# A change to a kernel

A Trainium2 kernel in raw Bass. Each change is traced through the code before it is run; then its result is given, and at the end why.

## The inputs

From the reference program:

~~~python
D_MODEL = 1024
BATCH = 1
SEQ = 256
DEPTH = 2
GRID_W = 64
CTX_LEN = 256
MLA_HEADS = 8
QK_NOPE = 64
QK_ROPE = 32
V_HEAD = 64
Q_LORA = 384
KV_LORA = 256
CONV_CH = 256
CONV_WIDTH = 31
SC_CH = 256
SC_WIDTH = 3
N_BRANCH = 3
D_FF = int(math.ceil(8 * D_MODEL / 3 / 256)) * 256
N_MOD = 6
ROPE_THETA = 10000.0
EPS = 1e-6
Q_BLOCK = 128
Q_A_END = Q_LORA
KV_A_END = Q_A_END + KV_LORA + QK_ROPE
GLU_END = KV_A_END + 2 * CONV_CH
SC_END = GLU_END + 3 * SC_CH
GATE_END = SC_END + N_BRANCH * D_MODEL
IN_COLS = GATE_END
kernel_name = 'hybrid_mla_conformer_shortconv_dit'
_drawn_inputs = setup_inputs
def setup_inputs(seed: int = 0) -> dict:
    key = jax.random.key(seed)
    ks = iter(jax.random.split(key, 32))
    def nrm(shape, scale):
        return jax.random.normal(next(ks), shape, jnp.float32) * scale
    def gain(shape):
        return 1.0 + nrm(shape, 0.02)
    return {
        'x': nrm((BATCH, SEQ, D_MODEL), 1.0),
        'c': nrm((BATCH, D_MODEL), 1.0),
        'ctx': nrm((BATCH, CTX_LEN, D_MODEL), 1.0),
        'c_ctx': nrm((D_MODEL,), 1.0),
        'w_mod': nrm((DEPTH, D_MODEL, N_MOD * D_MODEL), 0.5 * D_MODEL ** -0.5),
        'b_mod': nrm((DEPTH, N_MOD * D_MODEL), 0.01),
        'ln1_g': gain((DEPTH, D_MODEL)),
        'w_in': nrm((DEPTH, D_MODEL, IN_COLS), D_MODEL ** -0.5),
        'q_a_norm_g': gain((DEPTH, Q_LORA)),
        'w_q_b': nrm((DEPTH, Q_LORA, MLA_HEADS * (QK_NOPE + QK_ROPE)), Q_LORA ** -0.5),
        'kv_a_norm_g': gain((DEPTH, KV_LORA)),
        'w_kv_b': nrm((DEPTH, KV_LORA, MLA_HEADS * (QK_NOPE + V_HEAD)), KV_LORA ** -0.5),
        'w_mla_o': nrm((DEPTH, MLA_HEADS * V_HEAD, D_MODEL), (MLA_HEADS * V_HEAD) ** -0.5),
        'conv_dw': nrm((DEPTH, CONV_WIDTH, CONV_CH), CONV_WIDTH ** -0.5),
        'conv_dw_b': nrm((DEPTH, CONV_CH), 0.01),
        'conv_ln_g': gain((DEPTH, CONV_CH)),
        'conv_ln_b': nrm((DEPTH, CONV_CH), 0.01),
        'w_conv_o': nrm((DEPTH, CONV_CH, D_MODEL), CONV_CH ** -0.5),
        'sc_dw': nrm((DEPTH, SC_WIDTH, SC_CH), SC_WIDTH ** -0.5),
        'w_sc_o': nrm((DEPTH, SC_CH, D_MODEL), SC_CH ** -0.5),
        'w_o': nrm((DEPTH, D_MODEL, D_MODEL), D_MODEL ** -0.5),
        'ln2_g': gain((DEPTH, D_MODEL)),
        'w_ff1': nrm((DEPTH, D_MODEL, D_FF), D_MODEL ** -0.5),
        'w_ff3': nrm((DEPTH, D_MODEL, D_FF), D_MODEL ** -0.5),
        'w_ff2': nrm((DEPTH, D_FF, D_MODEL), D_FF ** -0.5),
        'final_g': gain((D_MODEL,)),
    }
def setup_inputs(seed=0):
    import zlib
    import numpy as np
    out = dict(_drawn_inputs(seed))
    spreads = {}
    factors = {'ctx': 4.631,
     'b_mod': 3.288,
     'ln1_g': 5.147,
     'q_a_norm_g': 27.337,
     'w_q_b': 2.718,
     'kv_a_norm_g': 26.359,
     'conv_dw_b': 64.0,
     'conv_ln_g': 200.0,
     'conv_ln_b': 200.0,
     'ln2_g': 21.222,
     'final_g': 23.082}
    for name, (base, spread) in spreads.items():
        noise = np.random.default_rng([zlib.crc32(name.encode()), seed]).standard_normal(out[name].shape)
        drawn = base * np.exp(spread * noise) if base else spread * noise
        out[name] = __import__('jax').numpy.asarray(drawn.astype(out[name].dtype))
    for name, factor in factors.items():
        out[name] = (out[name] * factor).astype(out[name].dtype)
    return out
~~~

## The kernel

This version passes the check below. Parts that the changes do not touch are left out, as marked.

~~~python
import math
from contextlib import ExitStack, contextmanager
import concourse.bass as bass
from concourse import mybir
D = 1024
SEQ = 256
DEPTH = 2
HEADS, NOPE, ROPE, VH = 8, 64, 32, 64
QL, KVL = 384, 256
CH = 256
TAPS, SC_TAPS = 31, 3
FF = 2816
GRID_W = 64
EPS = 1e-6
P = 128
DT = D // P
T = 2 * SEQ
# ... lines 18 to 21 left out
GATE0 = SC0 + 3 * CH
SCALE = (NOPE + ROPE) ** -0.5
CW = P
SLOTS = 4
SLOT = DT * CW
NMOD = 6
# ... lines 28 to 34 stand in the diff
ROWS = SCW + 2 * SC_TAPS
N_VEC = 9 + 1
FING, CVEC = 0, 8
# ... lines 38 to 42 left out
FF_GROUPS = [8, 8, 6]
HEAD_KINDS = ["keys", "queries", "values"]
AHEAD = 3
# ... lines 46 to 55 left out
class Tally:
    def __init__(self):
        self.n, self.var, self.step = 0, None, 0
    def now(self):
        return self.n if self.var is None else self.var * self.step + self.n
    def next(self):
        self.n += 1
        return self.now()
@contextmanager
def turns(eng, times, steps):
    before = [(t, t.n, k) for t, k in steps]
    with eng.Fori(0, times) as i:
        for t, _, k in before:
# ... lines 69 to 72 left out
        t.n, t.var, t.step = n + k * times, None, 0
class Tile:
    def __init__(self, bank, done, before, drained):
        self.bank, self.done, self.before, self.drained = bank, done, before, drained
class Place:
    def __init__(self):
        self.chunk, self.tiles, self.operand, self.unit, self.duo, self.square, self.added, self.heads, self.gates, self.mod = (Tally() for _ in range(10))
        self.turn = self.layers = 0
        self.uses = [Tally() for _ in range(4)]
        self.ring = 0
        self.z = 0
        self.split_by_slot = False
    def tile(self):
        b = self.ring % 4
        self.ring += 1
        before = self.uses[b].now()
        return Tile(b, self.tiles.next(), before, self.uses[b].next())
    @contextmanager
    def loop(self, eng, times, chunks=0, tiles=0, operands=0, units=0, duos=0, squares=0, heads=0, gates=0, mods=0, extra=()):
        self.ring = 0
        steps = [(self.chunk, chunks), (self.tiles, tiles), (self.operand, operands),
                 (self.unit, units), (self.duo, duos), (self.square, squares), (self.heads, heads), (self.gates, gates), (self.mod, mods), *extra]
        steps += [(u, (tiles - b + 3) // 4 if tiles > b else 0) for b, u in enumerate(self.uses)]
        assert times > 1 and chunks % SLOTS == 0
        with turns(eng, times, steps) as i:
            yield i
        self.ring = 0
def build(nc, x, c, ctx_in, c_ctx, w_mod, b_mod, ln1_g, w_in, q_a_norm_g, w_q_b, kv_a_norm_g,
# ... lines 101 to 105 left out
    with stack:
        def sb(name, shape, dt=F32):
            return stack.enter_context(nc.sbuf_tensor(name, shape, dt))
        def sem(name):
            return stack.enter_context(nc.semaphore(name))
# ... lines 111 to 116 left out
        G = sb("G", [P, DT, T])
        Uhi = sb("Uhi", [P, 9, T], F32R)
        Ulo = sb("Ulo", [P, 9, T], F32R)
        QT, CT0, AT0, CO0, SO0 = 0, 3, 5, 0, 2
        ATT = sb("ATT", [P, 7 * T])
# ... lines 122 to 125 left out
        PR = sb("PR", [P, 2, T])
        KR = PR[NOPE:NOPE + ROPE, 0, :]
        PAD = TAPS // 2
        U = sb("U", [P, 2, 2, SEQ + 2 * PAD])
        ACC = sb("ACC", [P, 2, T])
        C = sb("C", [P, 2, 2, SEQ + 2])
        BG = sb("BG", [P, 2, T])
        V = sb("V", [P, 4, HEADS * VH])
        SQ, TG = V[:, 0:2, :], V[:, 2:4, :]
        SUM = sb("SUM", [P, T])
        ROOT = sb("ROOT", [P, T])
        RSTD = sb("RSTD", [P, T])
        Z = sb("Z", [P, 2, T])
# ... lines 139 to 144 stand in the diff
        CTH = sb("CTH", [P, 16])
        CS = sb("CS", [P, 2, DT])
        CV = sb("CV", [P, DT, 32])
        WARM = sb("WARM", [P, 8])
        NM = sb("NM", [P, 2])
# ... lines 150 to 167 stand in the diff
        PT = stack.enter_context(nc.psum_tensor("probsT", [P, T], F32))
        PV = stack.enter_context(nc.psum_tensor("attended", [P, T], F32))
# ... lines 170 to 176 left out
        slot_free = sem("slot_free")
        hi_done = sem("hi_done")
        lo_done = [sem(f"lo_done{b}") for b in range(SLOTS)]
        mod_in = [sem(f"mod_in{b}") for b in range(MSLOTS)]
        first_in = [[sem(f"first_in{p}{e}") for e in range(2)] for p in range(PARTS)]
# ... lines 182 to 187 stand in the diff
        tile_done = sem("tile_done")
        drained = [sem(f"drained{b}") for b in range(4)]
# ... lines 190 to 206 left out
        pool_step = sem("pool_step")
# ... lines 208 to 213 left out
        cond_done = sem("cond_done")
# ... lines 215 to 218 left out
        def parts(kind, slot):
# ... lines 220 to 222 left out
            if kind == "keys":
                raw = Wraw[:, slot, 0:4 * P].rearrange("p (k h e d) -> p k h e d", k=2, h=2, e=2)
# ... lines 225 to 230 left out
            src = Wraw[:, slot, 0:groups * raw_w].rearrange("p (g n) -> p g n", g=groups)
            dst = [w[:, slot, 0:groups * packed_w].rearrange("p (g n) -> p g n", g=groups) for w in (Whi, Wlo)]
# ... lines 233 to 261 left out
        NS = [2, 1]
        half = [slice(s * SEQ, (s + 1) * SEQ) for s in range(2)]
# ... lines 264 to 270 left out
        def _(sp):
# ... lines 272 to 275 left out
            def load(w, row0, k, col, width):
                slot, n = at.chunk.n % SLOTS, at.chunk.n
                if at.chunk.var is not None:
                    sp.wait_ge(lo_done[slot], at.chunk.var * (at.chunk.step // SLOTS) + n // SLOTS)
                    sp.sem_inc(slot_free, 1)
                elif n >= SLOTS:
                    sp.wait_ge(lo_done[slot], n // SLOTS)
                sp.dma_start(Wraw[:, slot, 0:k * width].rearrange("p (k n) -> p k n", k=k),
                             w[row0:row0 + k * P, bass.ds(col, width)].rearrange(
                                 "(k p) n -> p k n", p=P)).then_inc(raw_in[slot], 16)
# ... lines 286 to 300 stand in the diff
                load(w_in[l], 0, DT, cols[n], ROPE if cols[n] == ROPE0 else CW)
            sp.dma_start(G[:, 0:4, :].rearrange("p (t h) n -> p t (h n)", t=2),
                         x[0].rearrange("(t p) d -> p t d", p=P)).then_inc(x_in, 16)
            sp.dma_start(G[:, 4:8, :].rearrange("p (t h) n -> p t (h n)", t=2),
# ... lines 305 to 318 left out
            for part in range(PARTS):
                if part == 2:
                    sp.wait_ge(sq_done, DT)
# ... lines 322 to 329 left out
            for l in range(DEPTH):
                wi = w_in[l]
# ... lines 332 to 364 left out
                    gate(PAIRS - 1, j)
                for j in range(4):
# ... lines 367 to 399 stand in the diff
                            down(i)
                    g0 += n
            for h in range(2):
                for j in range(2):
                    sp.wait_ge(out_ready, 2 * h + j + 1)
                    sp.dma_start(out[0, j * P:(j + 1) * P, h * T:(h + 1) * T],
                                 X[:, 2 * h + j, :]).then_inc(stored, 16)
            sp.wait_ge(stored, 64)
        @block.gpsimd
        def _(pool):
            at = Place()
            step = Tally()
            def mark(ins):
                ins.then_inc(pool_step, 1)
                return step.next()
# ... lines 415 to 423 stand in the diff
                v = mark(pool.memset(SUM[:, :], 0.0))
                pool.wait_ge(pool_step, v)
            def add_square(n):
# ... lines 427 to 430 left out
                pool.tensor_tensor(SUM[:, 0:n], SUM[:, 0:n], SQ[:, slot, 0:n], ALU.add).then_inc(sq_summed, 1)
                at.square.next()
                at.added.next()
            def look(kind="plain"):
                split_lo(pool, 0, at, kind)
# ... lines 436 to 442 left out
            pool.memset(U[:, :, :, :].rearrange("p a b c -> p (a b c)"), 0.0).then_inc(padded, 1)
# ... lines 444 to 502 left out
        def _(act):
            at = Place()
            def look(kind="plain"):
                split_hi(act, at, kind)
            def copy_out(dst, n=T, func=ACT.Copy, scale=1.0, m=P):
                t = at.tile()
                act.wait_ge(tile_done, t.done)
                act.activation(dst, banks[t.bank][0:m, 0:n], func, scale=scale).then_inc(drained[t.bank], 1)
                return t
            def square(src, n, i, count):
# ... lines 513 to 517 left out
                act.activation(SQ[:, slot, 0:n], src, ACT.Square).then_inc(sq_done, 1)
                at.square.next()
            def root(n, width):
                t = at.tile()
                act.wait_ge(tile_done, t.done)
                act.activation(ROOT[:, 0:n], banks[t.bank][:, 0:n], ACT.Sqrt, bias=EPS,
                               scale=1.0 / width).then_inc(root_done, 1)
            warmed = iter(range(8))
            def load_sqrt():
                w = next(warmed)
# ... lines 528 to 535 stand in the diff
                    act.wait_ge(mod_cols, at.turn)
                act.activation(ROW[:, 0:n], S[0][:, 0:n], ACT.Copy).then_inc(mod_rows, 1)
                at.turn += 1
            def operand(dst, src, z=True, scale=1.0):
# ... lines 540 to 542 left out
                act.activation(dst, src, ACT.Copy, scale=scale).then_inc(op_hi, 1)
# ... lines 544 to 571 left out
            for l in range(DEPTH):
# ... lines 573 to 705 left out
                outs = []
                def group(first_done=None):
                    before = outs[-2:]
                    for j in range(2):
                        look(next(nxt))
                        if before:
                            act.wait_ge(drained[before[j].bank], before[j].drained)
                        copy_out(TG[:, j, 0:TQ], TQ, ACT.Tanh, 0.5)
                        if j == 0 and first_done:
                            first_done()
                    for j in range(2):
                        look(next(nxt))
                        outs.append(at.tile())
# ... lines 719 to 739 left out
                act.wait_ge(tile_done, at.tiles.now() - 2)
                for k in range(DT):
                    t = outs[DT + k]
                    act.wait_ge(drained[t.bank], t.drained)
                    operand(Hhi[:, k, 0:TQ], G[:, k, 0:TQ], z=False, scale=0.5)
                def residual_squares(m):
# ... lines 746 to 757 stand in the diff
                for g, n in enumerate(FF_GROUPS):
                    last = g == len(FF_GROUPS) - 1
                    with at.loop(act, n // 2, chunks=4, tiles=4, operands=2) as i:
                        for j in range(2):
                            look()
                            t = at.tile()
                            act.wait_ge(tile_done, t.done)
                            act.activation(TG[:, j, 0:TQ], banks[t.bank][:, 0:TQ], ACT.Tanh,
                                           scale=0.5).then_inc(gate_tanh, 1)
                        for j in range(2):
                            look()
                            t = at.tile()
                            act.wait_ge(drained[t.bank], t.drained)
# ... lines 771 to 778 stand in the diff
                        for j in range(8):
                            if j < DT - AHEAD:
                                look()
                            residual_squares(j)
                    else:
                        if last:
                            at.ring = 0
                            for j in range(8):
                                if j == 6:
# ... lines 788 to 793 stand in the diff
                                for j in range(4):
                                    look()
                                    at.tile()
                root(SEQ if l == DEPTH - 1 else T, D)
            act.wait_ge(fin_z, DT)
            for h in range(2):
                for j in range(2):
                    t = at.tile()
                    act.wait_ge(tile_done, t.done)
                    act.activation(X[:, 2 * h + j, :], banks[t.bank][:, :], ACT.Copy).then_inc(out_ready, 1)
        @block.vector
        def _(dve):
            at = Place()
            step = Tally()
            add, mult, sub = ALU.add, ALU.mult, ALU.subtract
            def mark(ins):
                ins.then_inc(dve_step, 1)
                return step.next()
            def after_all():
                dve.wait_ge(dve_step, step.now())
            def settle():
                after_all()
                if at.operand.n:
                    dve.wait_ge(op_lo, at.operand.now())
            def look(kind="plain"):
                split_lo(dve, 1, at, kind)
            def full():
                t = at.tile()
                dve.wait_ge(tile_done, t.done)
# ... lines 823 to 825 left out
            def mod_add_part(part):
                at.turn += 1
                dve.wait_ge(mod_cols, at.turn)
                here = slice(part * PART, (part + 1) * PART)
                for s in range(2):
                    last = dve.tensor_tensor(
# ... lines 832 to 837 stand in the diff
                dve.wait_ge(mod_cols, at.turn)
                first = turn * TURN
                for s in range(2):
                    last = dve.tensor_tensor(
                        MOD[:, l, first:first + TURN, s].rearrange("p (j c) -> p c j", c=4),
                        PT[:, :].rearrange("p (c j r) -> p c j r", c=4, j=4)[:, :, :, s],
                        PAR[:, 2, first + l * NMOD * DT:first + l * NMOD * DT + TURN].rearrange("p (j c) -> p c j", c=4), add)
                last.then_inc(mod_done, 1)
# ... lines 846 to 851 left out
            def low(dst, src, hi, scale=None, shift=None):
                dve.wait_ge(op_hi, at.operand.now() + 1)
                if scale is not None:
                    ins = [dve.scalar_tensor_tensor(dst, src, scale, hi.bitcast(F32), mult, sub)]
                elif shift is not None:
                    ins = [dve.scalar_tensor_tensor(dst[:, h], src[:, h], b, hi[:, h].bitcast(F32), add, sub)
                           for h, b in shift]
                else:
                    ins = [dve.tensor_tensor(dst, src, hi.bitcast(F32), sub)]
# ... lines 861 to 882 left out
            def normed(l, n, tiles, raw0, to, gain):
                def low_part(k):
                    low(Ulo[:, to + k, 0:n], Z[:, k % 2, 0:n], Uhi[:, to + k, 0:n])
                for k in range(tiles):
                    settle()
                    dve.scalar_tensor_tensor(Z[:, k % 2, 0:n], G[:, raw0 + k, 0:n],
                                             PAR[:, l, gain + k:gain + k + 1], RSTD[:, 0:n],
                                             mult, mult).then_inc(z_done, 1)
# ... lines 891 to 893 left out
            def keep_raw(k, n):
                t = full()
                dve.wait_ge(sq_done, at.square.next())
                dve.tensor_copy(G[:, k, 0:n], banks[t.bank][:, 0:n]).then_inc(drained[t.bank], 1)
            t = full()
            dve.tensor_copy(PAR[:, 3, 0:CVEC + 2 * DT], banks[t.bank][:, 0:CVEC + 2 * DT]).then_inc(
                drained[t.bank], 1)
            dve.wait_ge(cond_tanh, 1)
            CSf = CS[:, :, :].rearrange("p s k -> p (s k)")
            mark(dve.scalar_tensor_tensor(CSf, CTH[:, :], 1.0, PAR[:, 3, CVEC:CVEC + 2 * DT], add, mult))
# ... lines 904 to 909 stand in the diff
                at.square.next()
            through(t)
            t = full()
            for b, n in enumerate((ROWS, ROWS, 2 * NMOD * DT)):
# ... lines 914 to 924 left out
            for l in range(DEPTH):
# ... lines 926 to 966 left out
                tanh_g.append(at.tile())
# ... lines 968 to 1088 left out
                def attended(m):
                    t = full()
                    dve.scalar_tensor_tensor(G[:, m, 0:TQ], G[:, m, 0:TQ], 1.0, banks[t.bank][:, 0:TQ],
                                             add, mult).then_inc(drained[t.bank], 1)
# ... lines 1093 to 1098 left out
                    if m < 3:
                        look(next(nxt))
                    do_taps(TAPS_IN_OUTPUT[l][m])
# ... lines 1102 to 1117 stand in the diff
                            dve.wait_ge(drained[before[j].bank], before[j].drained)
                        mark(dve.scalar_tensor_tensor(Z[:, j, 0:TQ], TG[:, j, 0:TQ], 1.0,
                                                      banks[t.bank][:, 0:TQ], add, mult))
                        after_all()
                        if j:
                            through(outs[-1])
                        dve.tensor_tensor(G[:, i * 2 + j, 0:TQ], G[:, i * 2 + j, 0:TQ], Z[:, j, 0:TQ],
                                          add).then_inc(drained[t.bank], 1)
                        outs.append(t)
                    do_taps(max(0, taps - 4))
# ... lines 1128 to 1163 left out
                def residual(m, mod):
                    t = full()
                    for s in range(NS[l]):
                        last = dve.scalar_tensor_tensor(X[:, m, half[s]], banks[t.bank][:, half[s]],
                                                        MOD[:, l, m + mod * DT, s:s + 1], X[:, m, half[s]],
                                                        mult, add)
                    last.then_inc(drained[t.bank], 1)
                    return t
                for j in range(DT):
# ... lines 1173 to 1192 stand in the diff
                            dve.scalar_tensor_tensor(Z[:, j, 0:TQ], TG[:, j, 0:TQ], 1.0, banks[t.bank][:, 0:TQ],
                                                     add, mult).then_inc(drained[t.bank], 1)
                        through(t)
# ... lines 1196 to 1217 stand in the diff
                take_root(T if l == 0 else SEQ, stat_root(l + 1, 0))
            for k in range(DT):
                dve.scalar_tensor_tensor(G[:, k, 0:SEQ], X[:, k, 0:SEQ], PAR[:, 3, FING + k:FING + k + 1],
                                         RSTD[:, 0:SEQ], mult, mult).then_inc(fin_z, 1)
        @block.tensor
        def _(pe):
            at = Place()
            def new_tile():
                t = at.tile()
                if not isinstance(t.before, int) or t.before > 0:
                    pe.wait_ge(drained[t.bank], t.before)
                return t
            def chunk():
# ... lines 1231 to 1233 left out
                else:
                    pe.wait_ge(lo_done[slot], at.chunk.var * (at.chunk.step // SLOTS) + (n // SLOTS + 1))
# ... lines 1236 to 1256 left out
            def tile_of(m, k, ops, o0, n, ready=None, width=None):
                _, last = gemm(chunk(), width or m, 0, m, k, ops, o0, n, ready)
                last.then_inc(tile_done, 1)
            def tiles_together(slots, ns, ready, before={}, inside={}):
                tiles = [new_tile() for _ in slots]
                for j in range(DT + 1):
                    if j in before:
                        before[j]()
                    if j < DT:
                        pe.wait_ge(op_hi, ready + j + 1)
                        for t, slot, n in zip(tiles, slots, ns):
                            w, dst = slice(j * P, (j + 1) * P), banks[t.bank][:, 0:n]
# ... lines 1269 to 1272 left out
                    if j:
                        pe.wait_ge(op_lo, ready + j)
                        for t, slot, n in zip(tiles, slots, ns):
                            w, dst = slice((j - 1) * P, j * P), banks[t.bank][:, 0:n]
# ... lines 1277 to 1282 left out
            def total(n, count):
# ... lines 1284 to 1289 left out
                    pe.wait_ge(sq_done, at.square.n - 1)
                    pe.matmul(banks[t.bank][:, 0:n], ONES[:, :], SQ[:, 1 - last, 0:n], start=True, stop=False)
# ... lines 1292 to 1311 stand in the diff
                for k in range(STEPS):
                    if k % 4 == 0:
                        pe.wait_ge(first_in[part][k // 4], 64)
                    raw = first_slot(part, k)
# ... lines 1316 to 1319 left out
            def mod_turn(blocks=4):
                if at.turn:
                    pe.wait_ge(mod_done, at.turn)
                at.turn += 1
                pe.wait_ge(mod_rows, at.turn)
                for f in range(blocks):
# ... lines 1326 to 1331 stand in the diff
            pe.transpose(banks[t.bank][:, 0:n], PST[0:n, 0, 3 * P:4 * P], IDN[0:n, 0:n]).then_inc(tile_done, 1)
            pe.wait_ge(cond_done, 1)
# ... lines 1334 to 1337 left out
            for k in range(DT):
                t = new_tile()
                for j in range(4):
                    src = G[:, 2 * j + k // 4, (k % 4) * P:(k % 4 + 1) * P]
# ... lines 1342 to 1356 left out
            for l in range(DEPTH):
# ... lines 1358 to 1364 left out
                seen = AHEAD
                at.square.n += 2
                if l:
                    mod_turn()
                def projection(n, m=P):
# ... lines 1370 to 1376 stand in the diff
                total(T, 2)
                for _ in range(2):
                    projection(TQ)
# ... lines 1380 to 1414 left out
                def gate_parts(*ends):
                    slot, t, j = chunk(), new_tile(), 0
                    for end in ends:
                        for j in range(j, end):
                            w, dst = slice(j * P, (j + 1) * P), banks[t.bank][:, 0:TQ]
# ... lines 1420 to 1436 left out
                def turn(d, h):
# ... lines 1438 to 1492 left out
                def mla(ready=None):
                    slot = chunk()
                    tiles = [new_tile() for _ in range(2)]
                    for j in range(4):
                        if ready and j == 3:
                            pe.wait_ge(op_lo, ready)
                        for q, t in enumerate(tiles):
                            dst, w = banks[t.bank][:, 0:TQ], slice(j * 2 * CW + q * P, j * 2 * CW + (q + 1) * P)
# ... lines 1501 to 1505 left out
                def over_channels(src):
                    t = new_tile()
                    for j in range(2):
                        last = pe.matmul(banks[t.bank][:, 0:TQ], ONES[:, :], src[:, j, 0:TQ], start=j == 0, stop=j == 1)
                    last.then_inc(tile_done, 1)
# ... lines 1511 to 1526 stand in the diff
                def squares_over_channels():
                    pe.wait_ge(conv_sq, l + 1)
                    over_channels(SQ)
                at.operand.n += 2
                group(SO0)
                group(SO0)
# ... lines 1533 to 1547 stand in the diff
                at.operand.n += DT
                for g, n in enumerate(FF_GROUPS):
                    last = g == len(FF_GROUPS) - 1
# ... lines 1551 to 1565 stand in the diff
                            at.ring = 0
                            hidden(0)
                        at.ring = 0
                    else:
                        with at.loop(pe, n // 2 - (1 if g == 0 else 0), chunks=4, tiles=4, operands=2):
                            hidden(0)
                    up = at.operand.n - n
                    def down(tiles):
                        for j in range(tiles):
# ... lines 1575 to 1590 stand in the diff
                tiles = [new_tile() for _ in range(2)]
                for k in range(4):
                    pe.wait_ge(fin_z, 4 * h + k + 1)
                    for j, t in enumerate(tiles):
# ... lines 1595 to 1601 left out
def kernel(**inputs):
# ... lines 1603 to 1607 left out
    for name in _INS:
        a = np.ascontiguousarray(inputs[name])
        arrays[f"in_{name}"] = a
        args.append(nc.dram_tensor(f"in_{name}", a.shape, mybir.dt.from_np(a.dtype), kind="ExternalInput").ap())
# ... lines 1612 to 1620 left out
    args.append(nc.dram_tensor("rope", (P, T), mybir.dt.float32, kind="ExternalInput").ap())
    args.append(nc.dram_tensor("out", (1, SEQ, D), mybir.dt.float32, kind="ExternalOutput").ap())
# ... lines 1623 to 1625 left out
~~~

## The check

Each version is built for the chip and then run in the instruction-level simulator with its race detector on. The run must end, and the outputs must be finite and agree with the reference within bounds. A version can fail by a data race, a semaphore race, a deadlock, NaN or inf, wrong values, a read of memory that it has not written, or a refusal by the build. The simulator fills memory that was never written with NaN and refuses most reads of bytes that still belong to an earlier tile. The race detector takes semaphore waits and drains, with what follows from them, as order. Queue order serves between TensorE's matmuls and transposes, except in the row-tile case below; on another engine it does not order a compute instruction's write after an earlier compute instruction's read, whatever the distance. It also counts as data races, when nothing orders them, two engines on one PSUM bank and 32-partition quadrant, reads included; two matmuls from different row tiles of one tiling mode into one bank and quadrant; and two Pool instructions in which different Q7 cores both read or both write the same 16 partitions, the cores being counted from each operand's start partition. A wait on an engine's compute instruction covers its earlier compute instructions. Most reads of SBUF or PSUM bytes last written under another tensor's name are refused, padding included.

## Change 1, to the kernel above

~~~diff
--- before.py
+++ after.py
@@ -28,7 +28,9 @@
 MSLOTS = 4
 TURN = 16
 STEPS = 8
-STEP_AFTER = (5, 6, 8, 9, 10, 12, 13, 14)
+STEP_AFTER = (5, 8, 11, 14)
+FOLDS_IN_GROUP = [0, 0, 2, 2, 2, 2, 2, 2]
+FOLDS_IN_OUTPUT = 4
 PARTS = 4
 PART = DT // PARTS
 LN1, LN2, QG, KVG, CB, LNG, LNB, CDW, SCW = 0, 8, 16, 19, 21, 23, 25, 27, 27 + 2 * TAPS
@@ -139,6 +141,7 @@
         TAB = sb("TAB", [P, T])
         IDN = sb("IDN", [P, P])
         ONES = sb("ONES", [P, P])
+        ROWSEL = sb("ROWSEL", [P, 64])
         PAR = sb("PAR", [P, 4, P])
         MOD = sb("MOD", [P, DEPTH, NMOD * DT, 2])
         AV = sb("AV", [P, DT, 2])
@@ -150,18 +153,26 @@
         RS = sb("RS", [P, 2])
         RR = sb("RR", [P, 2])
         PST = TG
+        def flat(ap):
+            return ap.rearrange("p a n -> p (a n)")
         def mod_slot(m, stage):
             if m < 3:
                 return ATT[:, m * 2 * T:(m + 1) * 2 * T]
-            last = {"projection": G[:, 6:8, :], "branches": PR[:, :, :]}.get(stage, ACC[:, :, :])
-            return last.rearrange("p a n -> p (a n)")
+            return flat({"projection": G[:, 6:8, :], "channels": ACC[:, :, :]}[stage])
+        def half_slot(m):
+            return flat(PR[:, :, :]) if m else ATT[:, 4 * T:6 * T]
+        def half_acc(s):
+            return ATT[:, s * 2 * T:(s + 1) * 2 * T]
+        def turn_acc(half, s):
+            a = 2 * (2 * half + s)
+            return flat(G[:, a:a + 2, :])
         def first_slot(part, k):
             if part == 2:
                 return G[:, k, :]
             if part == 1:
-                flat = (ACC[:, :, :].rearrange("p a n -> p (a n)"), BG[:, :, :].rearrange("p a n -> p (a n)"),
-                        U[:, :, :, :].rearrange("p a b n -> p (a b n)"), C[:, :, :, :].rearrange("p a b n -> p (a b n)"))
-                return flat[k // 2][:, k % 2 * T:(k % 2 + 1) * T]
+                space = (flat(ACC[:, :, :]), flat(BG[:, :, :]),
+                         U[:, :, :, :].rearrange("p a b n -> p (a b n)"), C[:, :, :, :].rearrange("p a b n -> p (a b n)"))
+                return space[k // 2][:, k % 2 * T:(k % 2 + 1) * T]
             return ATT[:, k * T:(k + 1) * T] if k < 6 else PR[:, k - 6, :]
         banks = [stack.enter_context(nc.psum_tensor(f"bank{b}", [P, T], F32)) for b in range(4)]
         S = [stack.enter_context(nc.psum_tensor(f"scores{b}", [P, T], F32)) for b in range(2)]
@@ -182,6 +193,10 @@
         first_used = sem("first_used")
         table_in = sem("table_in")
         mod_used = sem("mod_used")
+        half_in = [sem(f"half_in{b}") for b in range(2)]
+        half_used = sem("half_used")
+        turn_summed = sem("turn_summed")
+        selector = sem("selector")
         mod_rows = sem("mod_rows")
         mod_cols = sem("mod_cols")
         mod_done = sem("mod_done")
@@ -286,15 +301,18 @@
                 at.chunk.next()
             def mod(l, turn, k, half, stage):
                 m, n = at.mod.n % MSLOTS, at.mod.n
-                if at.mod.var is not None:
-                    sp.wait_ge(mod_used, at.mod.var * (at.mod.step // 2) + (n // 2 - 1))
-                    sp.sem_inc(slot_free, 1)
-                elif n >= MSLOTS:
-                    sp.wait_ge(mod_used, n // 2 - 1)
+                if n >= MSLOTS:
+                    sp.wait_ge(mod_used, n - MSLOTS + 1)
                 sp.dma_start(mod_slot(m, stage),
                              w_mod[l][bass.ds(k * P, P), (2 * turn + half) * D:(2 * turn + half + 1) * D]).then_inc(
                                  mod_in[m], 16)
                 at.mod.next()
+            def mod_half(n):
+                if n >= 2:
+                    sp.wait_ge(half_used, n - 1)
+                k, first = n % STEPS, (4 + n // STEPS) * D
+                sp.dma_start(half_slot(n % 2), w_mod[0][k * P:(k + 1) * P, first:first + D]).then_inc(
+                    half_in[n % 2], 16)
             def project(l, n):
                 cols = [KV0, KV0 + CW, GLU0 + CH, ROPE0, 0, CW, 2 * CW, GLU0 + CH + CW]
                 cols += [c0 + j * CW for c0 in (GLU0, SC0 + CH, SC0 + 2 * CH, SC0) for j in range(2)]
@@ -367,33 +385,55 @@
                     load(w_mla_o[l], 0, 4, j * 2 * CW, 2 * CW)
                 if l == 0:
                     sp.wait_ge(pv_done, len(duos_of(0)) * PAIRS)
-                for b, w in ((2, w_sc_o), (1, w_conv_o)):
-                    with at.loop(sp, 2, chunks=8, mods=4 if l == 0 else 0) as i:
-                        for g in range(2):
-                            for j in range(2):
-                                load(wi, 0, DT, i * (4 * CW) + (GATE0 + b * D + (2 * g + j) * CW), CW)
-                            for j in range(2):
-                                load(w[l], 0, 2, i * (4 * CW) + (2 * g + j) * CW, CW)
-                            if l == 0:
-                                for j in range(2):
-                                    mod(0, 2, i * 2 + (8 - 4 * b + g), j, "branches")
+                halves = iter(range(TURN))
+                def branch(b, w, i, g):
+                    for j in range(2):
+                        load(wi, 0, DT, i * (4 * CW) + (GATE0 + b * D + (2 * g + j) * CW), CW)
+                    for j in range(2):
+                        load(w[l], 0, 2, i * (4 * CW) + (2 * g + j) * CW, CW)
+                if l == 0:
+                    for g in range(8):
+                        branch(*((2, w_sc_o), (1, w_conv_o))[g // 4], g % 4 // 2, g % 2)
+                        if g:
+                            for _ in range(FOLDS_IN_GROUP[g]):
+                                mod_half(next(halves))
+                else:
+                    for b, w in ((2, w_sc_o), (1, w_conv_o)):
+                        with at.loop(sp, 2, chunks=8) as i:
+                            for g in range(2):
+                                branch(b, w, i, g)
                 for j in range(DT):
                     load(w_o[l], 0, DT, j * CW, CW)
+                    if l == 0 and j < FOLDS_IN_OUTPUT:
+                        mod_half(next(halves))
                 g0 = 0
                 for g, n in enumerate(FF_GROUPS):
-                    with at.loop(sp, n // 2, chunks=4, mods=4 if l == 0 else 0) as i:
-                        for b, w in enumerate((w_ff1, w_ff3)):
-                            for j in range(2):
-                                load(w[l], 0, DT, i * (2 * CW) + (g0 + j) * P, CW)
-                                if l == 0:
-                                    mod(1, g, i * 2 + b, j, "channels")
+                    def hidden(i, b):
+                        for j in range(2):
+                            load((w_ff1, w_ff3)[b][l], 0, DT, i * (2 * CW) + (g0 + j) * P, CW)
+                    if l == 0:
+                        def mods(count):
+                            for _ in range(count):
+                                mod(1, g, at.mod.n % TURN // 2, at.mod.n % 2, "channels")
+                        for i in range(n // 2):
+                            hidden(i, 0)
+                            if g or i:
+                                mods(2)
+                            hidden(i, 1)
+                            if g == 0 and i == 0:
+                                sp.wait_ge(half_used, TURN)
+                                sp.wait_ge(turn_summed, 2)
+                            mods(2 if g or i else 4)
+                    else:
+                        with at.loop(sp, n // 2, chunks=4) as i:
+                            for b in range(2):
+                                hidden(i, b)
                     def down(i):
                         for j in range(4):
                             load(w_ff2[l], g0 * P, n, i * (4 * CW) + j * CW, CW)
                     if l == 0 and n < STEPS:
                         down(0)
-                        for m in range(2 * n, TURN):
-                            mod(1, g, m // 2, m % 2, "channels")
+                        mods(TURN - 2 * n)
                         down(1)
                     else:
                         with at.loop(sp, 2, chunks=4) as i:
@@ -415,9 +455,12 @@
             v = mark(pool.memset(IDN[:, :], 0.0))
             pool.memset(CV[:, :, :], 0.0).then_inc(consts, 1)
             pool.memset(ONES[:, :], 1.0).then_inc(consts, 1)
+            mark(pool.memset(ROWSEL[:, :], 0.0))
             pool.wait_ge(pool_step, v)
             pool.affine_select(out=IDN[:, :], in_=IDN[:, :], compare_op=ALU.not_equal, fill=1.0,
                                base=0, pattern=[[-1, P]], channel_multiplier=1).then_inc(consts, 1)
+            pool.wait_ge(pool_step, step.now())
+            pool.memset(ROWSEL[:, 31:32], 1.0).then_inc(selector, 1)
             def clear_sum(roots):
                 if roots:
                     pool.wait_ge(root_done, roots)
@@ -528,8 +571,10 @@
                 act.activation(WARM[:, w:w + 1], ONES[:, 0:1], ACT.Sqrt)
             def mod_row(part=None):
                 n = T if part is None else P
-                if part is None:
-                    act.wait_ge(mod_used, STEPS * (at.turn - PARTS + 1))
+                if at.turn == PARTS:
+                    act.wait_ge(mod_used, TURN)
+                elif part is None:
+                    act.wait_ge(turn_summed, at.turn - PARTS + 1)
                 else:
                     act.wait_ge(first_used, part + 1)
                 if at.turn:
@@ -746,12 +791,12 @@
                     t = at.tile()
                     act.wait_ge(drained[t.bank], t.drained)
                     square(X[:, m, 0:TQ], TQ, m, DT)
-                if l == 0:
-                    mod_row()
                 load_sqrt()
                 for j in range(DT):
                     look()
                     residual_squares(j)
+                    if l == 0 and j == 5:
+                        mod_row()
                 root(TQ, D)
                 normed_h(l, 3, NS[l])
                 h0 = 0
@@ -771,8 +816,6 @@
                             act.activation(Uhi[:, i * 2 + j, 0:TQ], PR[:, j, 0:TQ],
                                            ACT.Copy).then_inc(op_hi, 1)
                             at.operand.next()
-                    if l == 0 and not last:
-                        mod_row()
                     if last:
                         load_sqrt()
                     if last and l == DEPTH - 1:
@@ -788,6 +831,13 @@
                                     mod_row()
                                 look()
                                 residual_squares(j)
+                            at.ring = 0
+                        elif l == 0:
+                            for j in range(8):
+                                if j == 4:
+                                    mod_row()
+                                look()
+                                at.tile()
                             at.ring = 0
                         else:
                             with at.loop(act, 2, chunks=4, tiles=4):
@@ -832,6 +882,39 @@
                         MOD[:, 0, 0:TURN, s].rearrange("p (h k) -> p h k", h=2)[:, :, here],
                         PT[:, 0:P].rearrange("p (h k r) -> p h k r", h=2, k=PART)[:, :, :, s],
                         PAR[:, 2, 0:TURN].rearrange("p (h k) -> p h k", h=2)[:, :, here], add)
+                last.then_inc(mod_done, 1)
+            def fold(raw, k, acc, done):
+                for s in range(2):
+                    c = CV[:, k, s:s + 1]
+                    if k == 0:
+                        last = dve.tensor_scalar(acc(s), raw, c, None, mult)
+                    else:
+                        last = dve.scalar_tensor_tensor(acc(s), raw, c, acc(s), mult, add)
+                last.then_inc(done, 1)
+            def fold_half(n):
+                dve.wait_ge(half_in[n % 2], 16 * (n // 2 + 1))
+                if n == STEPS:
+                    dve.wait_ge(turn_summed, 1)
+                elif n % STEPS:
+                    dve.wait_ge(half_used, n)
+                fold(half_slot(n % 2), n % STEPS, half_acc, half_used)
+            def fold_turn():
+                n = at.mod.n
+                dve.wait_ge(mod_in[n % MSLOTS], 16 * (n // MSLOTS + 1))
+                if n % TURN < 2:
+                    dve.wait_ge(turn_summed, n // TURN + 1)
+                else:
+                    dve.wait_ge(mod_used, n - 1)
+                fold(mod_slot(n % MSLOTS, "channels"), n % TURN // 2, lambda s: turn_acc(n % 2, s), mod_used)
+                at.mod.next()
+            def mod_add_halves():
+                at.turn += 1
+                dve.wait_ge(mod_cols, at.turn)
+                for s in range(2):
+                    last = dve.tensor_tensor(
+                        MOD[:, 0, 2 * TURN:3 * TURN, s].rearrange("p (h j b) -> p h b j", h=2, j=4),
+                        PT[:, :].rearrange("p (h b j r) -> p h b j r", h=2, b=2, j=4)[:, :, :, :, s],
+                        PAR[:, 2, 2 * TURN:3 * TURN].rearrange("p (h j b) -> p h b j", h=2, j=4), add)
                 last.then_inc(mod_done, 1)
             def mod_add(l, turn):
                 at.turn += 1
@@ -904,6 +987,8 @@
             after_all()
             dve.wait_ge(consts, 3)
             dve.tensor_scalar(CV[:, :, 0:2].rearrange("p k s -> p s k"), CS[:, :, :], 0.5, None, mult).then_inc(cond_done, 1)
+            dve.wait_ge(cond_done, 1)
+            at.mod.n = TURN
             for k in range(DT):
                 t = full()
                 dve.tensor_copy(X[:, k, :], banks[t.bank][:, :]).then_inc(drained[t.bank], 1)
@@ -1102,16 +1187,21 @@
                 settle()
                 dve.wait_ge(q_ready, at.heads.now())
                 outs = []
+                halves = iter(range(TURN))
                 def group(i, taps=0, first_done=None):
-                    gates, before = [], outs[-2:]
+                    gates, before, folds = [], outs[-2:], FOLDS_IN_GROUP[len(outs) // 2] if l == 0 else 0
                     for j in range(2):
                         look(next(nxt))
                         gates.append(at.tile())
                         if j == 0 and first_done:
                             first_done()
                         do_taps(max(0, min(2, taps - 2 * j)))
+                        if j and folds:
+                            fold_half(next(halves))
                     for j in range(2):
                         look(next(nxt))
+                        if j and folds > 1:
+                            fold_half(next(halves))
                         t = full()
                         dve.wait_ge(drained[gates[j].bank], gates[j].drained)
                         if before:
@@ -1173,20 +1263,25 @@
                     if j == 0:
                         look()
                     if l == 0 and j == 0:
-                        mod_add(0, 2)
                         dve.wait_ge(mod_done, at.turn)
+                    if l == 0 and j == DT - 1:
+                        mod_add_halves()
                     residual(j, 2)
                     if j:
                         look()
+                    if l == 0 and j < FOLDS_IN_OUTPUT:
+                        fold_half(next(halves))
                 at.square.n += DT
                 gains(l, 3, LN2, NS[l])
                 take_root(TQ, stat_root(l, 4))
                 normed_h(l, 3, NS[l])
                 for g, n in enumerate(FF_GROUPS):
-                    with at.loop(dve, n // 2, chunks=4, tiles=4, operands=2, gates=2) as i:
+                    def hidden(i):
                         free = [at.uses[2 + j].now() for j in range(2)]
                         for j in range(2):
                             look()
+                            if l == 0:
+                                fold_turn()
                             t = full()
                             dve.wait_ge(gate_tanh, at.gates.next())
                             dve.wait_ge(drained[2 + j], free[j])
@@ -1196,22 +1291,39 @@
                         dve.wait_ge(op_lo, at.operand.now())
                         for j in range(2):
                             look()
+                            if l == 0:
+                                fold_turn()
                             t = full()
                             dve.scalar_tensor_tensor(PR[:, j, 0:TQ], Z[:, j, 0:TQ], 0.5, banks[t.bank][:, 0:TQ],
                                                      mult, mult).then_inc(drained[t.bank], 1)
                             low(Ulo[:, i * 2 + j, 0:TQ], PR[:, j, 0:TQ], Uhi[:, i * 2 + j, 0:TQ])
+                    if l == 0:
+                        for i in range(n // 2):
+                            at.ring = 0
+                            hidden(i)
+                        at.ring = 0
+                    else:
+                        with at.loop(dve, n // 2, chunks=4, tiles=4, operands=2, gates=2) as i:
+                            hidden(i)
                     if g == len(FF_GROUPS) - 1 and l == DEPTH - 1:
                         for j in range(8):
                             residual(j, 5)
                             if j < DT - AHEAD:
                                 look()
+                    elif l == 0:
+                        for j in range(8):
+                            residual(j, 5)
+                            look()
+                            if n < STEPS and j < TURN - 2 * n:
+                                fold_turn()
+                        at.ring = 0
+                        if g < len(FF_GROUPS) - 1:
+                            mod_add(1, g)
                     else:
                         with at.loop(dve, 2, chunks=4, tiles=4) as i:
                             for j in range(4):
                                 residual(i * 4 + j, 5)
                                 look()
-                        if l == 0 and g < len(FF_GROUPS) - 1:
-                            mod_add(1, g)
                 at.square.n += DT
                 if l == 0:
                     gains(1, 0, LN1, 2)
@@ -1292,20 +1404,33 @@
                 pe.wait_ge(sq_done, at.square.n)
                 pe.matmul(banks[t.bank][:, 0:n], ONES[:, :], SQ[:, last, 0:n],
                           start=False, stop=True).then_inc(tile_done, 1)
-            def mod_step(stage):
-                k = at.mod.n // 2 % STEPS
-                if k == 0 and at.turn:
-                    pe.wait_ge(mod_rows, at.turn)
+            def mod_step():
+                k = at.mod.n // 2
                 raw = []
                 for _ in range(2):
                     m, n = at.mod.n % MSLOTS, at.mod.n
                     pe.wait_ge(mod_in[m], 16 * (n // MSLOTS + 1))
-                    raw.append(mod_slot(m, stage))
+                    raw.append(mod_slot(m, "projection"))
                     at.mod.next()
                 for j in range(4):
                     last = pe.matmul(S[0][32 * j:32 * (j + 1), :], CV[:, k, :],
                                      raw[j // 2][:, (j % 2) * T:(j % 2 + 1) * T], start=k == 0, stop=k == STEPS - 1)
-                last.then_inc(mod_used, 1)
+                    if j % 2:
+                        last.then_inc(mod_used, 1)
+            def over_inputs(dst, src):
+                for s in range(2):
+                    for j in range(4):
+                        last = pe.matmul(S[0][32 * j:32 * (j + 1), dst], ROWSEL[:, 31 - s:63 - s], src(s, j),
+                                         start=s == 0, stop=s == 1)
+                last.then_inc(turn_summed, 1)
+            def sum_half(h):
+                pe.wait_ge(half_used, STEPS * (h + 1))
+                n = T // 2
+                over_inputs(slice(h * n, (h + 1) * n), lambda s, j: half_acc(s)[:, j * n:(j + 1) * n])
+            def sum_turn(g):
+                pe.wait_ge(mod_rows, at.turn)
+                pe.wait_ge(mod_used, TURN * (g + 2))
+                over_inputs(slice(0, T), lambda s, j: turn_acc(j // 2, s)[:, j % 2 * T:(j % 2 + 1) * T])
             def first_steps(part):
                 if part:
                     pe.wait_ge(mod_rows, part)
@@ -1326,6 +1451,7 @@
                     last = pe.transpose(PT[:, f * P:(f + 1) * P], ROW[:, f * P:(f + 1) * P], IDN[:, :])
                 last.then_inc(mod_cols, 1)
             pe.wait_ge(consts, 3)
+            pe.wait_ge(selector, 1)
             pe.wait_ge(shared_in, 48)
             t = new_tile()
             n = CVEC + 2 * DT
@@ -1370,7 +1496,10 @@
                     nonlocal seen
                     tile_of(m, DT, H, 0, n, o)
                     if l == 0 and seen in STEP_AFTER:
-                        mod_step("projection")
+                        if seen == STEP_AFTER[0]:
+                            pe.wait_ge(mod_rows, at.turn)
+                        mod_step()
+                        mod_step()
                     seen += 1
                 projection(T, 2 * ROPE)
                 projection(TQ)
@@ -1511,16 +1640,16 @@
                 mla(at.operand.n)
                 for _ in range(3):
                     mla()
-                def group(o0, first_done=None):
+                def group(o0, first_done=None, half_done=None):
                     for j in range(2):
                         tile_of(P, DT, H, 0, TQ)
                         if j == 0 and first_done:
                             first_done()
+                    if half_done:
+                        half_done()
                     pe.wait_ge(op_lo, at.operand.n)
                     for j in range(2):
                         tile_of(P, 2, O, o0, TQ)
-                    if l == 0:
-                        mod_step("branches")
                 def mean_over_channels():
                     pe.wait_ge(conv_a, l + 1)
                     over_channels(ACC)
@@ -1533,15 +1662,18 @@
                 group(SO0, mean_over_channels)
                 group(SO0, squares_over_channels)
                 at.operand.n += 2
-                for _ in range(4):
-                    group(CO0)
+                for g in range(4, 8):
+                    half_done = l == 0 and sum(FOLDS_IN_GROUP[:g]) == STEPS
+                    group(CO0, None, (lambda: sum_half(0)) if half_done else None)
                 o = at.operand.n
                 at.operand.n += DT
                 first_tiles((TQ,) * 2, o)
-                if l == 0:
-                    mod_turn()
                 for j in range(2, DT):
                     tile_of(P, DT, H, 0, TQ, o)
+                    if l == 0 and j == 5:
+                        sum_half(1)
+                    if l == 0 and j == 6:
+                        mod_turn()
                 at.square.n += DT
                 total(TQ, DT)
                 o = at.operand.n
@@ -1551,15 +1683,11 @@
                     def hidden(done):
                         for j in range(done, 4):
                             tile_of(P, DT, H, 0, TQ, o)
-                            if l == 0 and j % 2:
-                                mod_step("channels")
                         at.operand.next()
                         at.operand.next()
                     if g == 0:
                         at.ring = 0
                         first_tiles((TQ,) * AHEAD, o)
-                        if l == 0:
-                            mod_step("channels")
                         hidden(AHEAD)
                     if l == 0:
                         for _ in range(n // 2 - (1 if g == 0 else 0)):
@@ -1575,16 +1703,15 @@
                             tile_of(P, n, O, 0, TQ, up)
                     if last and l == DEPTH - 1:
                         down(8)
-                    elif last:
-                        down(4)
-                        while at.mod.n % TURN:
-                            mod_step("channels")
-                        down(4)
+                    elif l == 0:
+                        down(6 if last else 4)
+                        sum_turn(g)
+                        down(2 if last else 4)
+                        if not last:
+                            mod_turn()
                     else:
                         with at.loop(pe, 2, chunks=4, tiles=4):
                             down(4)
-                        if l == 0:
-                            mod_turn()
                 at.square.n += DT
                 total(SEQ if l == DEPTH - 1 else T, DT)
             for h in range(2):
~~~

### Trace

1. Hunks in order.
- Constants: `STEP_AFTER` shrinks to 4 entries; `FOLDS_IN_GROUP` and `FOLDS_IN_OUTPUT = 4` are new.
- `ROWSEL` [P,64] in SBUF.
- New views: `half_slot` (ATT 4T:6T, PR), `half_acc` (ATT 0:4T), `turn_acc` (all of G).
- New semaphores: `half_in`, `half_used`, `turn_summed`, `selector`.
- SP: `mod` waits per transfer; `mod_half` streams turn 2 through two slots; branches of layer 0 are unrolled; halves also follow the first four `w_o` loads; MLP mods are regrouped.
- Pool: builds `ROWSEL`.
- ACT: `mod_row` moves and gets new waits; in layer 0 the output tiles of the first two `FF_GROUPS` are unrolled.
- DVE: `fold`, `fold_half`, `fold_turn`, `mod_add_halves`; folds sit in groups, output and MLP.
- PE: `mod_step` only in projection, twice per place; `over_inputs` writes S[0].

2. Projection. Four places with two `mod_step()` each give 8 steps and 16 transfers. Each step increments `mod_used` twice, after j=1 and after j=3, so it ends at 16. ACT's `act.wait_ge(mod_used, TURN)` matches. SP transfer n waits for n-3, which is the release of transfer n-4 in the same slot: n=4 waits 1, n=15 waits 12. This balances.

3. `ROWSEL`. Pool clears it with a mark, waits `pool_step` at `step.now()`, then sets column 31 to 1. PE waits `selector`. The slice `31 - s:63 - s` is 32 wide and puts the ones in column s, so row 32j+s gets the partition sum of `src(s, j)`. Each j is its own quadrant; s=0 starts and s=1 accumulates. `sum_half(1)` starts again in the same bank at columns 256:512. By the Trainium skill's page on PSUM, `first_mm` clears bits and not data, so columns 0:256 survive.

4. Who frees ATT and PR for the halves? SP waits `pv_done` before the branches, the first half goes out only in group 2, and DVE's first write of `half_acc` waits `half_in[0]`. The order passes through the DMA. The old branch mods used the same bytes from group 0 on.

5. Fold dependences. `fold_half(n)` ends with `half_used` = n+1. For n=1 the wait is 1, for n=8 it is `turn_summed` 1, for n=9 it is 9. Each in-place accumulate thus waits for the preceding one. `sum_half(0)` sits in group 6, since 2+2+2+2 over groups 2 to 5 is 8, and waits `half_used` 8. DVE's fold 8 comes in group 6 after its second look, and PE needs only the gate chunks before `sum_half(0)`. No cycle there.

6. `fold_turn`: n=16 and 17 wait `turn_summed` 2, n=18 waits `mod_used` 17 (fold 16), n=32 waits `turn_summed` 3. PE produces the third with `sum_turn(0)` after `mod_used` 32. G is rewritten only after `turn_summed` 2, which PE issues after output tile j=5, hence after all `w_o` operands were split. This holds.

7. How far ahead does DVE look? This decides whether the transfers can deadlock. In the last block of layer 1 there are 8 `w_ff2` chunks (`down(8)`) but only `if j < DT - AHEAD: look()`, 5 looks, so 3 had been looked at beforehand. Going backwards, every other down has 8 looks for 8 chunks, every `hidden` 4 for 4, the output loop 8 for 8, and every group 4 for 4. The body of `normed_h` is left out; no printed line puts a look in it. So at any tile c in a group, DVE first looks at chunk c+3. PE's `first_tiles((TQ,) * AHEAD, o)` and `seen = AHEAD` agree.

8. MLP transfers with that lead. SP loads chunks 0 to 3, then mods 16 to 19, chunks 4 and 5, mod 20 (needs fold 16), mod 21 (needs fold 17), chunks 6 and 7, mods 22 and 23. DVE: look 3, fold 16, look 4, fold 17, look 5, fold 18, look 6, fold 19. Mod 21 needs fold 17, which needs chunk 4, already issued. Mod 23 needs fold 19, after chunk 6, already issued. It runs.

9. Halves within groups. Number branch chunks 0 to 31. SP issues halves 2(g-2) and 2(g-2)+1 after chunk 4g+3. DVE in group g looks at 4g+3 and 4g+4, folds, looks at 4g+5 and 4g+6, folds again. For g=3: half 2 waits `half_used` 1 and half 3 waits 2, after chunk 15; fold 1 came in group 2 after look 14. No cycle through group 7's own halves: half 11 waits 10, and folds 0 to 9 are over in group 6.

10. Halves among the `w_o` loads. SP's order is: halves 10 and 11, load out0, half 12, load out1, half 13, load out2, half 14, load out3, half 15.
- `sp.wait_ge(half_used, n - 1)`: half 12 needs 11 (fold 10), half 13 needs 12 (fold 11), half 14 needs 13 (fold 12).
- DVE in group 7: look 31, look out0, fold 10, look out1, look out2, fold 11.

Half 12 passes, as fold 10 needs only out0. Half 13 waits on fold 11, but fold 11 stands behind `look(next(nxt))` for out2, whose load stands behind half 13 on SP.

11. Does a look always block DVE? The body of `split_lo` is left out, and `lo_done` is counted once per chunk, so Pool and DVE may share chunks by slot. If DVE skipped out2, fold 11 would go through. Then DVE's output loop begins with `if j == 0: look()`, which is out3, before `residual(0, 2)` and `fold_half(12)`. SP issues out3 only after half 14, which needs `half_used` 13 from that same fold 12. The same circle closes one chunk later. Of two adjacent chunks, DVE would have to skip both to escape; an alternation by slot leaves one of them to it.

12. Can another line break the circle? `half_used` is incremented only by `fold_half`, and `w_o` is loaded only by SP, in program order. `half_in` has two slots, so there is no slack as with MSLOTS = 4. PE and ACT would stall after it: SP never issues the next `w_o` chunk.

13. Later places, briefly. `mod_add_halves` at j=7 follows PE's `mod_turn` at j=6, and ACT's `mod_row` after j=5 waits `turn_summed` 2: consistent. PR's rewrite in the MLP comes after `turn_summed` 2, hence after fold 15.

14. Weighing. Sums, accumulators and slot counts agree, and no unordered access was found. The fault met first is the wait cycle between SP's `mod_half(13)` (or `mod_half(14)`) and DVE's look at a chunk that SP has yet to load; it lies in program order and occurs on every schedule. The remaining doubt is the unseen `split_lo` and `normed_h`. The forecast is a hang in layer 0 at the passage from branches to output projection.

Verdict before the run: it deadlocks (chance of passing: 17 in 100).

### Result

The version deadlocked.

~~~text
DeadlockException: Deadlock detected!
simulate(): machine quiescent with 42 timeline(s) still parked — deadlock:
  core 0 I-1150: parked on SemWait { wait: SyncWait { sync_type: semaphore, id: 144, ant_name: Some("sq_done"), wait_mode: sem_ge_imm, wait_value: Some(14), wait_reg: None }, receive_overhead_ns: 35 }
  core 0 I-1973: parked on SemWait { wait: SyncWait { sync_type: semaphore, id: 108, ant_name: Some("raw_in3"), wait_mode: sem_ge_imm, wait_value: Some(288), wait_reg: None }, receive_overhead_ns: 4 }
  core 0 I-315: parked on SemWait { wait: SyncWait { sync_type: semaphore, id: 133, ant_name: Some("half_used"), wait_mode: sem_ge_imm, wait_value: Some(12), wait_reg: None }, receive_overhead_ns: 0 }
  core 0 I-4190: parked on SemWait { wait: SyncWait { sync_type: semaphore, id: 111, ant_name: Some("hi_done"), wait_mode: sem_ge_imm, wait_value: Some(72), wait_reg: None }, receive_overhead_ns: 7 }
  core 0 I-8528: parked on SemWait { wait: SyncWait { sync_type: semaphore, id: 148, ant_name: Some("op_hi"), wait_mode: sem_ge_imm, wait_value: Some(22), wait_reg: None }, receive_overhead_ns: 29 }
[cut]
~~~

## Trying a fix

Step 10 found it: SP's wait for `half_used` 12 is half 13's; `raw_in3` 288 and `hi_done` 72 concern chunk 71, likely out2, still unloaded. Each output half must follow one more load. The moved `mod_add_halves` also lost the `mod_done` wait that followed its predecessor.

~~~diff
--- before.py
+++ after.py
@@ -405,5 +405,5 @@
                 for j in range(DT):
                     load(w_o[l], 0, DT, j * CW, CW)
-                    if l == 0 and j < FOLDS_IN_OUTPUT:
+                    if l == 0 and 1 <= j <= FOLDS_IN_OUTPUT:
                         mod_half(next(halves))
                 g0 = 0
@@ -1267,4 +1267,5 @@
                     if l == 0 and j == DT - 1:
                         mod_add_halves()
+                        dve.wait_ge(mod_done, at.turn)
                     residual(j, 2)
                     if j:
~~~

Half 13 now follows out2, so fold 11 can finish; halves 14 and 15 follow out3 and out4, the chunks before folds 12 and 13. All four halves still go out, before the MLP loads. The added wait counts only an earlier DVE increment. The remaining risk is a later race or value fault hidden by the early stop, in the folds or the left-out `gains`. Chance of passing: 72 in 100.

The patched version passed the check.

The run confirms the shifted halves cure the hang; a chip was not tried. "Each output half must follow one more load" is too wide: half 12 needs only fold 10, which follows out0. The added `mod_done` wait may be more order than needed: it guesses that left-out `gains` has no such wait. The streaming and folds stay.

## Why change 1 failed

The rule is the code's program order: SP may wait for a fold only after it has issued every chunk that DVE splits before that fold. Before the change, layer 0 issued nothing between the `w_o` loads, so no fold could hold one back. The Trainium skill's DMA page places semaphore waits on the issuing sequencer, before dispatch, so a chip would hang too; not run.

The trace in hindsight. Step 10 decided it, and the count in the message is the one it derived.

Step 7 derived the three-chunk lead from printed looks but left `normed_h` open, and step 11 could not see `split_lo`. The result settles the main doubt: SP stopped at half 13, so `half_used` ended at 11 and fold 11 did not run. Step 11's fallback circle at half 14 was not reached. Step 8 is supported by the patched version, which keeps its lines. Step 13's order of `mod_turn`, `mod_row` and `mod_add_halves` also stands there, but with one more wait on `mod_done`, so the run does not show whether that place was sound without it.

To carry over. When a change inserts a waiting transfer into a queue that also issues other loads, place the consumer's increment among that consumer's own waits for those loads, look-ahead included, and check that every load it needs before the increment is issued ahead of the transfer's wait.
